# A change to a kernel

A Trainium2 kernel in Tile. Each change is traced through the code before it is run; then its result is given, and at the end why.

## The inputs

From the reference program:

~~~python
D_MODEL = 1024
BATCH = 1
SEQ = 256
DEPTH = 2
HEAD_DIM = 64
Q_BLOCK = 128
NSA_HEADS = 8
NSA_KV_HEADS = 2
CMP_LEN = 32
CMP_STRIDE = 16
CMP_HIDDEN = 256
SLC_LEN = 64
SLC_TOPN = 16
NSA_WINDOW = 512
FORCE_SCORE = 1e4
SB_HEADS = 4
SWA_HEADS = 4
SWA_KV_HEADS = 2
SWA_WINDOW = 128
NUM_BUCKETS = 32
MAX_DISTANCE = 128
N_BIAS_HEADS = NSA_HEADS + SWA_HEADS
D_FF = 2816
NORM_EPS = 1e-6
NEG_INF = -1e30
N_BRANCHES = 3
SPLIT_SIZES = (
    NSA_HEADS * HEAD_DIM,
    NSA_KV_HEADS * HEAD_DIM, NSA_KV_HEADS * HEAD_DIM,
    NSA_KV_HEADS * HEAD_DIM, NSA_KV_HEADS * HEAD_DIM,
    NSA_KV_HEADS * HEAD_DIM, NSA_KV_HEADS * HEAD_DIM,
    3 * NSA_HEADS,
    SB_HEADS * HEAD_DIM, SB_HEADS * HEAD_DIM, SB_HEADS * HEAD_DIM,
    SWA_HEADS * HEAD_DIM, SWA_KV_HEADS * HEAD_DIM, SWA_KV_HEADS * HEAD_DIM,
    N_BRANCHES * D_MODEL,
)
D_IN = sum(SPLIT_SIZES)
SPLIT_POINTS = tuple(int(p) for p in np.cumsum(SPLIT_SIZES)[:-1])
GRID_W = 64
CTX_LEN = 256
EPS = 1e-6
def setup_inputs(seed=0):
    out = dict(first_inputs(seed))
    for name, value in second_inputs(seed + 1).items():
        if name != "x":
            out[name + "_2"] = value
    return out
def setup_inputs(seed=0):
    import zlib
    import numpy as np
    out = dict(_drawn_inputs(seed))
    spreads = {}
    factors = {'ffn1_norm': 3.906,
     'mix_norm': 3.49,
     'nsa_q_norm': 8.0,
     'nsa_k_norm': 8.0,
     'swa_q_norm': 8.0,
     'swa_k_norm': 8.0,
     'swa_sinks': 62.592,
     'ffn2_norm': 4.733,
     'norm_mix_g_2': 4.305,
     'norm_mlp_g_2': 25.041,
     'hy_conv_b_2': 4.547,
     'attn_sink_2': 8.0,
     'final_g_2': 20.576,
     'ret_log_rate_2': 27.712,
     'od_w_in_2': 8.0,
     'od_w_out_2': 8.0}
    for name, (base, spread) in spreads.items():
        noise = np.random.default_rng([zlib.crc32(name.encode()), seed]).standard_normal(out[name].shape)
        drawn = base * np.exp(spread * noise) if base else spread * noise
        out[name] = jnp.asarray(drawn.astype(out[name].dtype))
    for name, factor in factors.items():
        out[name] = (out[name] * factor).astype(out[name].dtype)
    return out
~~~

## The kernel

This version passes the check below. Parts that the changes do not touch are left out, as marked.

~~~python
import math
from contextlib import ExitStack
import numpy as np
import concourse.bacc as bacc
import concourse.bass as bass
import concourse.tile as tile
from concourse import mybir
from concourse.bass_utils import run_bass_kernel_spmd
F32 = mybir.dt.float32
F32R = mybir.dt.float32r
AF = mybir.ActivationFunctionType
ALU = mybir.AluOpType
AX = mybir.AxisListType
PS = bass.MemoryType.PSUM
DRAM = bass.MemoryType.DRAM
D = 1024
S = 256
F1 = 2816
F2 = 4096
NEG = -1e30
EPS = 1e-6
L = 256
NAT = 5
FFN_MORE = dict(wraw=3, whi=1, wlo=1)
MIX_MORE = dict(whi=1)
def consts():
    c = {}
    p = np.arange(128)
    c["ident"] = np.eye(128, dtype=np.float32)
    i = np.arange(384)
# ... lines 31 to 48 left out
    t = np.arange(S)
# ... lines 50 to 75 left out
class Net:
# ... lines 77 to 84 left out
        self.tp = pool("tp", 4, space=PS)
# ... lines 86 to 96 left out
    def setup(self):
# ... lines 98 to 100 left out
        self.x = self.act.tile([128, 2, D], F32, name="x")
# ... lines 102 to 108 left out
        ps = self.tp.tile([128, 16], F32, name="tp")
# ... lines 110 to 146 left out
        ps = self.tp.tile([128, 2, 128], F32, name="tp")
# ... lines 148 to 167 left out
    def gain(self, name, l):
        if name == "ffn1_norm":
            return self.v0[:, 8 * l:8 * l + 8]
        r = self.vrow[name] + 8 * l
        return self.va[:, r:r + 8]
    def wtile(self, name, shape):
        own = {"wraw": 4, "whi": 3, "wlo": 3}[name]
        more = self.more.get(name, 0)
# ... lines 176 to 179 left out
        self.more_pool, self.more, self.turn = pool, k, {}
# ... lines 181 to 195 left out
    def gemm(self, lhs, nk, src, c0, cn, nt, k_base=0, mid=None, done=None, skew=(False, False)):
# ... lines 197 to 228 left out
    def gemm_t(self, hT, nk, src, c0, cn, tok, skew=False):
# ... lines 230 to 280 left out
            ps = self.tp.tile([128, 2, 256], F32, name="tp")
# ... lines 282 to 311 left out
                ps = self.tp.tile([128, 2, 256], F32, name="tp")
# ... lines 313 to 322 left out
            ps = self.tp.tile([128, 2, 128], F32, name="tp")
# ... lines 324 to 342 left out
    def residual(self, x, lhs, nk, src, f, nxt=None):
# ... lines 344 to 351 left out
    def ffn(self, x, pre, wg, wu, wd, nxt, hook):
        nc, tc = self.nc, self.tc
        lhs, r = pre[1]()
        with tc.tile_pool(name="ffn", bufs=2) as fp:
# ... lines 356 to 359 left out
            for c0 in range(0, F1, 512):
                cn = min(512, F1 - c0)
                nb = cn // 128
                g = self.gemm(lhs, 8, wg, c0, cn, 2)
                u = self.gemm(lhs, 8, wu, c0, cn, 2)
                for t in range(2):
                    sg = fp.tile([128, 512], F32, name="sg")
                    nc.scalar.activation(sg[:, :cn], g[t][:, :cn], AF.Silu, scale=r[:, t:t + 1])
# ... lines 368 to 370 left out
                    ps = self.tp.tile([128, 4, 128], F32, name="tp")
                    for b in range(nb):
                        nc.tensor.transpose(ps[:, b], av[:, b * 128:b * 128 + 128], self.ident)
                    sl = (slice(None), slice(c0 // 128, c0 // 128 + nb), slice(t * 128, t * 128 + 128))
                    nc.scalar.copy(ahi[sl], ps[:, :nb])
                    nc.vector.tensor_sub(alo[sl], ps[:, :nb], ahi[sl].bitcast(F32))
# ... lines 377 to 384 left out
    def bias_strips(self):
# ... lines 386 to 388 left out
        with self.tc.tile_pool(name="bs", bufs=1) as bp:
# ... lines 390 to 395 left out
            ps = self.tp.tile([128, 512], F32, name="tp")
# ... lines 397 to 400 left out
            nc.gpsimd.dma_start(self.bscratch, once.rearrange("(o h) i -> o (h i)", o=1).to_broadcast([128, 12 * 384]))
    def strip(self, pool, h0):
        t = pool.tile([128, 4, 256], F32, name="strip", bufs=2)
# ... lines 404 to 407 left out
    def head_stats(self, mp, src, n, r):
        nc = self.nc
        ss = self.sm.tile([128, 2, 8], F32, name="hs")
        for t in range(2):
            sq = self.act.tile([128, 8, 64], F32, name="junk", bufs=2)
            nc.scalar.activation(sq[:, :n], src[:, t].rearrange("p (h d) -> p h d", d=64), AF.Square)
            nc.vector.tensor_reduce(ss[:, t, :n], sq[:, :n], axis=AX.X, op=ALU.add)
        ms = self.sm.tile([128, 2, 8], F32, name="hm")
        nc.vector.tensor_scalar(ms[:, :, :n], ss[:, :, :n], 1.0 / 64, EPS, op0=ALU.mult, op1=ALU.add)
        nc.gpsimd.tensor_tensor(r, ms[:, :, :n],
                                self.mhalf[:, :2 * n].rearrange("p (t h) -> p t h", t=2), op=ALU.pow)
    def nat(self, mp, w, c0, cn, lhs, r, name):
# ... lines 420 to 422 left out
        for t in range(2):
            nc.scalar.activation(o[:, t, :cn], acc[t][:, :cn], AF.Copy, scale=r[:, t:t + 1])
        return o[:, :, :cn]
    def normed_q(self, mp, src, n, gain, name):
# ... lines 427 to 430 left out
        nc.vector.tensor_mul(v, v, r[:, :, :n, None].to_broadcast([128, 2, n, 64]))
        qT = mp.tile([128, n // 2, 256], F32, name=name, bufs=1)
        for i in range(0, n // 2, 2):
            ps = self.tp.tile([128, 2, 256], F32, name="tp")
# ... lines 435 to 438 left out
            nc.scalar.activation(qT[:, i:i + 2], ps, AF.Copy, scale=gain)
        return qT
    def normed_k(self, mp, src, name):
# ... lines 442 to 444 left out
        kd = mp.tile([128, 2, 2, 2, 64], F32, name="kdup", bufs=1)
        for j in range(2):
            for t in range(2):
                nc.vector.tensor_mul(kd[:, t, :, j], src[:, t].rearrange("p (g d) -> p g d", d=64),
                                     r[:, t, :2, None].to_broadcast([128, 2, 64]))
        return kd
    def put_halves(self, dst0, dst1, ps, gain):
        nc = self.nc
        nc.scalar.activation(dst0, ps[0:64], AF.Copy, scale=gain[0:64])
# ... lines 454 to 467 stand in the diff
        return hi, lo
    def compress(self, mp, kv1, l, out):
        nc, a = self.nc, self.a
        A = self.act.tile([128, 2, 2, 128], F32, name="junk", bufs=2)
        ide = self.ident.rearrange("p (i two) -> p two i", two=2)
        for kv in range(2):
            ps = self.tp.tile([128, 2, 2, 64], F32, name="tp")
# ... lines 475 to 479 left out
            nc.scalar.copy(A[:, kv].rearrange("p g (t i) -> p g t i", t=2), ps)
        B = mp.tile([128, 16, 2, 2, 16], F32, name="nat", bufs=NAT)
        nc.gpsimd.memset(B, 0.0)
        for j in range(16):
            pos = self.vb[:, 36 + l * 16 + j:37 + l * 16 + j]
            nc.vector.tensor_scalar(B[:, j, :, :, 0:15], A[:, :, :, j:j + 113:8], pos, None, op0=ALU.add)
        hp = self.tp.tile([128, 256], F32, name="tp")
        w2 = mp.tile([128, 2, 2, 64], F32, name="cw2", bufs=1)
        for kv, n in enumerate("kv"):
            nc.gpsimd.dma_start(w2[:, kv], a["nsa_cmp_%s_w2" % n][l].rearrange("(h p) m -> p h m", p=128))
        def part(kv, q):
# ... lines 491 to 493 left out
            for jj in range(4):
                j = q * 4 + jj
                c = 32 * (2 * (j % 2) + kv)
                nc.tensor.matmul(hp[c:c + 32], B[:, j, kv].rearrange("p g n -> p (g n)"), raw[:, jj],
                                 start=j < 2, stop=j >= 14)
        def finish():
            hs = mp.tile([128, 256], F32, name="chs", bufs=1)
            nc.scalar.copy(hs, hp)
            pt = self.tp.tile([128, 2, 2, 32], F32, name="tp")
# ... lines 503 to 505 left out
            nc.scalar.activation(th, pt, AF.Tanh, scale=0.5)
            hid = mp.tile([128, 2, 2, 32], F32, name="chid", bufs=1)
            nc.vector.scalar_tensor_tensor(hid, th, 1.0, pt, op0=ALU.add, op1=ALU.mult)
            po = self.tp.tile([32, 2, 64], F32, name="tp")
# ... lines 510 to 513 left out
            nc.scalar.activation(c, po, AF.Copy, scale=0.5)
# ... lines 515 to 519 left out
            nc.vector.tensor_scalar(ms[:32, :1], ss[:32, :1], 1.0 / 64, EPS, op0=ALU.mult, op1=ALU.add)
            r = self.sm.tile([128, 32], F32, name="rs")
            nc.gpsimd.tensor_tensor(r[:32, :1], ms[:32, :1], self.mhalf[:32, :1], op=ALU.pow)
            kd = mp.tile([32, 2, 64], F32, name="ckd", bufs=1)
            for j in range(2):
                nc.vector.tensor_scalar(kd[:, j], kc, r[:32, 0:1], None, op0=ALU.mult)
            ps = self.tp.tile([128, 2, 16], F32, name="tp")
            nc.tensor.transpose(ps.rearrange("p g n -> p (g n)"), kd.rearrange("p j d -> p (j d)"), self.ident[:32, :32])
            kn = self.va[:, self.vrow["nsa_k_norm"] + l:self.vrow["nsa_k_norm"] + l + 1]
            self.put_halves(self.KC[0:64, :, 0], self.KC[64:128, :, 1], ps, kn)
            out.append(vc)
        return [lambda kv=kv, q=q: part(kv, q) for q in range(4) for kv in range(2)] + [finish]
    def key_tiles(self, kd, dst, gain):
        nc = self.nc
        for g in range(2):
            ps = self.tp.tile([128, 2, 128], F32, name="tp")
# ... lines 536 to 542 stand in the diff
    def nsa(self, mp, t, g, qT, strip, sc, vs, vw, vc, gates, yhi, ylo):
        nc = self.nc
        nk = 128 * (t + 1)
        nb = t + 1
        tok = slice(t * 128, t * 128 + 128)
        S = mp.tile([128, 4, 2, nk], F32, name="big", bufs=4)
        for pr in range(2):
# ... lines 550 to 563 stand in the diff
        psc = self.tp.tile([128, 2, 32], F32, name="tp")
        for pr in range(2):
            nc.tensor.matmul(psc[:, pr], qT[:, 2 * g + pr, tok], self.KC[:, g].rearrange("p h n -> p (h n)"), start=True, stop=True)
        C = mp.tile([128, 4, 16], F32, name="C", bufs=2)
        nc.vector.scalar_tensor_tensor(C, psc.rearrange("p a (h n) -> p (a h) n", n=16), 0.125, sc[:, t], op0=ALU.mult, op1=ALU.add)
        mx = self.sm.tile([128, 12], F32, name="mx")
        nc.vector.tensor_reduce(mx[:, 0:4], C, axis=AX.X, op=ALU.max)
        nc.vector.tensor_reduce(mx[:, 4:12].rearrange("p (h b) -> p h b", b=2), S, axis=AX.X, op=ALU.max)
        nm = self.sm.tile([128, 12], F32, name="nm")
        nc.vector.tensor_scalar(nm, mx, -1.0, None, op0=ALU.mult)
        sm = self.sm.tile([128, 12], F32, name="sme")
        nc.vector.tensor_tensor(C, C, nm[:, 0:4, None].to_broadcast([128, 4, 16]), op=ALU.add)
        nc.scalar.activation(C, C, AF.Exp)
        nc.vector.tensor_reduce(sm[:, 0:4], C, axis=AX.X, op=ALU.add)
        for hl in range(4):
            for b in range(2):
                i = 4 + 2 * hl + b
                nc.scalar.activation(S[:, hl, b], S[:, hl, b], AF.Exp, bias=nm[:, i:i + 1], accum_out=sm[:, i:i + 1])
# ... lines 582 to 586 left out
        pc = self.PC[:, g]
        nc.vector.tensor_mul(pc[:, :, g], C, w[:, 0:4, None].to_broadcast([128, 4, 16]))
        for hl in range(4):
            for b in range(2):
                i = 4 + 2 * hl + b
                nc.vector.tensor_scalar(S[:, hl, b], S[:, hl, b], w[:, i:i + 1], None, op0=ALU.mult)
        PT = mp.tile([128, 2 * nb, 4, 128], F32, name="big", bufs=4)
        per = 4 // (2 * nb)
        for h0 in range(0, 4, per):
            ps = self.tp.tile([128, per, 2 * nb, 128], F32, name="tp")
            for j in range(per):
                for b in range(2):
                    for kb in range(nb):
                        nc.tensor.transpose(ps[:, j, b * nb + kb], S[:, h0 + j, b, kb * 128:kb * 128 + 128], self.ident)
            dst = PT[:, :, h0:h0 + per].rearrange("p b h t -> p h b t")
            if (h0 // per) % 2 == 0:
                nc.scalar.copy(dst, ps)
            else:
                nc.vector.tensor_copy(dst, ps)
        psc = self.tp.tile([32, 4, 128], F32, name="tp")
        for hl in range(4):
            nc.tensor.transpose(psc[:, hl], pc[:, hl].rearrange("p g n -> p (g n)"), self.ident)
        pcT = mp.tile([32, 4, 128], F32, name="pcT", bufs=1)
        nc.scalar.copy(pcT, psc)
        y = self.tp.tile([128, 2, 128], F32, name="tp")
        for e in range(2):
            o = y[64 * e:64 * e + 64]
            nc.tensor.matmul(o, vc, pcT[:, e::2], start=True, stop=False)
            for b, v in ((0, vs), (1, vw)):
                for kb in range(nb):
                    nc.tensor.matmul(o, v[:, kb, g * 64:g * 64 + 64], PT[:, b * nb + kb, e::2], start=False,
                                     stop=b == 1 and kb == nb - 1)
        self.put_split(yhi[:, 2 * g:2 * g + 2, tok], ylo[:, 2 * g:2 * g + 2, tok], y)
    def stick(self, mp, skT, sv, yhi, ylo):
        nc = self.nc
        Z = mp.tile([128, 4, 384], F32, name="big", bufs=4)
        neg = self.sbneg[:, None, :].to_broadcast([128, 2, 128])
# ... lines 624 to 634 stand in the diff
        nc.scalar.activation(E, E, AF.Exp, scale=-1.0)
        nc.scalar.activation(E, E, AF.Ln, bias=1.0)
        nc.vector.scalar_tensor_tensor(E, Z, 0.0, E, op0=ALU.max, op1=ALU.add)
        for pr in range(2):
            h = slice(2 * pr, 2 * pr + 2)
            ps = self.tp.tile([128, 2, 256], F32, name="tp")
            nc.tensor.matmul(ps, self.tri, E[:, h, 0:256], start=True, stop=False)
            nc.tensor.matmul(ps[:, :, 128:256], self.ones, E[:, h, 256:384], start=False, stop=True)
            nc.vector.tensor_sub(Z[:, h, 0:256], Z[:, h, 0:256], ps)
        ps = self.tp.tile([128, 4, 128], F32, name="tp")
        nc.tensor.matmul(ps, self.tri, E[:, :, 256:384], start=True, stop=True)
        nc.vector.tensor_sub(Z[:, :, 256:384], Z[:, :, 256:384], ps)
        nc.scalar.activation(Z, Z, AF.Exp)
        y = self.tp.tile([128, 2, 256], F32, name="tp")
        for pr in range(2):
            for e in range(2):
                h = 2 * pr + e
                o = y[64 * e:64 * e + 64, pr]
                nc.tensor.matmul(o, sv[:, 0, h * 64:h * 64 + 64], Z[:, h, 0:256], start=True, stop=False)
                nc.tensor.matmul(o[:, 128:256], sv[:, 1, h * 64:h * 64 + 64], Z[:, h, 256:384], start=False, stop=True)
        self.put_split(yhi[:, 4:6], ylo[:, 4:6], y)
    def swa(self, mp, t, wqT, strip, wv, sink, yhi, ylo):
        nc = self.nc
        nb = t + 1
        nk = 128 * nb
        tok = slice(t * 128, t * 128 + 128)
        S = mp.tile([128, 4, nk], F32, name="big", bufs=4)
# ... lines 662 to 673 stand in the diff
            nc.vector.tensor_scalar(S[:, h], S[:, h], w[:, h:h + 1], None, op0=ALU.mult)
        PT = mp.tile([128, nb, 4, 128], F32, name="big", bufs=4)
        per = 4 // nb
        for h0 in range(0, 4, per):
            ps = self.tp.tile([128, per, nb, 128], F32, name="tp")
            for j in range(per):
                for kb in range(nb):
                    nc.tensor.transpose(ps[:, j, kb], S[:, h0 + j, kb * 128:kb * 128 + 128], self.ident)
            nc.scalar.copy(PT[:, :, h0:h0 + per].rearrange("p b h t -> p h b t"), ps)
        y = self.tp.tile([128, 2, 128], F32, name="tp")
        for pr in range(2):
            for e in range(2):
                for kb in range(nb):
                    nc.tensor.matmul(y[64 * e:64 * e + 64, pr], wv[:, kb, pr * 64:pr * 64 + 64], PT[:, kb, 2 * pr + e],
                                     start=kb == 0, stop=kb == nb - 1)
        self.put_split(yhi[:, 6:8, tok], ylo[:, 6:8, tok], y)
    def softmax_sink(self, S, rows, sink):
        nc = self.nc
        mx = self.sm.tile([128, 4], F32, name="smx")
        nc.vector.tensor_reduce(mx, S, axis=AX.X, op=ALU.max)
        nc.vector.tensor_tensor(mx, mx, sink, op=ALU.max)
        nm = self.sm.tile([128, 4], F32, name="snm")
        nc.vector.tensor_scalar(nm, mx, -1.0, None, op0=ALU.mult)
        sm = self.sm.tile([128, 4], F32, name="ssm")
        for h, row in enumerate(rows):
# ... lines 699 to 705 left out
        return w
    def mixer(self, x, l, pre, nxt):
        nc, tc, a = self.nc, self.tc, self.a
        lhs, r = pre[1]()
        gain = lambda n: self.va[:, self.vrow[n] + l:self.vrow[n] + l + 1]
# ... lines 711 to 723 stand in the diff
            skT = mp.tile([128, 2, 256], F32, name="skT")
            for i in range(2):
                ps = self.tp.tile([128, 2, 256], F32, name="tp")
                for j in range(2):
# ... lines 728 to 742 stand in the diff
            strips = [self.strip(mp, 0), self.strip(mp, 4)]
            sc = mp.tile([128, 2, 2, 4, 16], F32, name="sc")
            nc.gpsimd.memset(sc, NEG)
            for g in range(2):
                nc.vector.tensor_copy(sc[:, g, 0, :, 0:7], strips[g][:, :, 159:256:16])
                nc.vector.tensor_copy(sc[:, g, 1, :, 0:15], strips[g][:, :, 31:256:16])
            q = self.nat(mp, w, 0, 512, lhs, r, "q")
# ... lines 750 to 757 stand in the diff
            nc.vector.tensor_scalar(gates[:, 0, 0], gates[:, 0, 0], self.rowvalid, None, op0=ALU.mult)
            self.drain_fill()
            for g in range(2):
                for t in range(2):
                    self.nsa(mp, t, g, qT, strips[g], sc[:, g], kv1[:, :, 384:512], kv2[:, :, 128:256], vc[0], gates, yhi, ylo)
            bg = {}
            def gate(b, h):
                acc = self.gemm(lhs, 8, w, 2584 + b * 1024 + h * 512, 512, 2)
                g = mp.tile([128, 2, 512], F32, name="nat", bufs=NAT)
                r2 = mp.tile([128, 2], F32, name="rhalf", bufs=2)
                nc.vector.tensor_scalar(r2, r[:, :2], 0.5, None, op0=ALU.mult)
# ... lines 769 to 775 stand in the diff
                acc = self.gemm(lambda kt, t: (yhi[:, kt, t * 128:t * 128 + 128], ylo[:, kt, t * 128:t * 128 + 128]),
                                nk, src, h * 512, 512, 2, k_base=k0)
                g = bg.pop((b, h))
                for t in range(2):
                    m = M[:, t, h * 512:h * 512 + 512]
                    if b == 1:
                        nc.vector.scalar_tensor_tensor(m, g[:, t], 1.0, acc[t], op0=ALU.add, op1=ALU.mult)
                    else:
                        nc.vector.scalar_tensor_tensor(g[:, t], g[:, t], 1.0, acc[t], op0=ALU.add, op1=ALU.mult)
# ... lines 785 to 793 left out
            mhi = mp.tile([128, 8, 256], F32R, name="yhi")
            mlo = mp.tile([128, 8, 256], F32R, name="ylo")
            for h in range(2):
                self.split_T(M, h, None, mhi, mlo)
# ... lines 798 to 802 left out
    def ada_setup(self):
# ... lines 804 to 806 left out
        nc.scalar.activation(th, cv, AF.Tanh, scale=0.5)
        nc.vector.tensor_scalar(th, th, 1.0, 0.5, op0=ALU.add, op1=ALU.mult)
        self.cT = self.const.tile([128, 8, 32], F32, name="cT")
        nc.vector.memset(self.cT, 0.0)
        for tok in range(2):
            nc.vector.tensor_mul(self.cT[:, :, tok], cv[:, tok * 8:tok * 8 + 8], th[:, tok * 8:tok * 8 + 8])
        self.mods = [self.dram.tile([2, 6 * D], F32, name="mods%d" % i) for i in range(2)]
    def ada(self, i, grp):
# ... lines 815 to 817 left out
        def step(kt, hf):
            if kt == 0 and hf == 0:
                st["ps"] = self.tp.tile([128, 512], F32, name="tp")
                st["bias"] = bias = self.ffp.tile([128, 512], F32, name="adab", bufs=1)
                nc.gpsimd.memset(bias, 0.0)
                for c in range(4):
                    n0 = (grp * 4 + c) * 512
                    nc.gpsimd.dma_start(bias[32 * c:32 * c + 2], a["ada_b_2"][i:i + 1, n0:n0 + 512].to_broadcast([2, 512]))
# ... lines 826 to 840 left out
    def mod_columns(self, i):
# ... lines 842 to 844 left out
        ps = self.tp.tile([128, 96], F32, name="tp")
# ... lines 846 to 848 left out
        for kind, n in ((1, "norm_mix_g_2"), (4, "norm_mlp_g_2")):
            r = self.vrow[n] + 8 * i
            for t in range(2):
                nc.vector.scalar_tensor_tensor(m[:, t, kind], m[:, t, kind], 1.0, self.va[:, r:r + 8],
                                               op0=ALU.add, op1=ALU.mult)
        return m
    def mod_row(self, pool, i, tok, kind, name):
        t = pool.tile([128, D], F32, name=name) if pool else name
        self.nc.gpsimd.dma_start(t, self.mods[i][tok:tok + 1, kind * D:kind * D + D].to_broadcast([128, D]))
# ... lines 858 to 863 left out
    def sine(self, pool, arg):
# ... lines 865 to 868 left out
        nc.vector.tensor_scalar(k, k, magic, None, op0=ALU.add)
        nc.vector.tensor_scalar(k, k, -magic, None, op0=ALU.add)
        c1 = 6.28125
        nc.vector.scalar_tensor_tensor(arg, k, -c1, arg, op0=ALU.mult, op1=ALU.add)
        nc.vector.scalar_tensor_tensor(arg, k, -(2 * math.pi - c1), arg, op0=ALU.mult, op1=ALU.add)
# ... lines 874 to 876 left out
    def hyena_filter(self):
# ... lines 878 to 880 left out
        with tc.tile_pool(name="hyf", bufs=1) as hp:
            zT = self.load_to(hp, eng=nc.gpsimd, src=a["c_hyz"], shape=[33, 256], name="hyz")
            tn = self.load_to(hp, eng=nc.gpsimd, src=a["c_hyt"], shape=[128, 2], name="hyt")
            w1 = self.load_to(hp, eng=nc.gpsimd, src=a["hy_w1_2"][0], shape=[33, 64], name="hyw1")
            w2 = self.load_to(hp, eng=nc.gpsimd, src=a["hy_w2_2"][0], shape=[64, 64], name="hyw2")
            w3 = self.load_to(hp, eng=nc.gpsimd, src=a["hy_w3_2"][0], shape=[64, 1024], name="hyw3")
            dec = self.load_to(hp, eng=nc.gpsimd, src=a["hy_decay_2"].rearrange("l two d -> l (two d)").to_broadcast([128, 1024]), shape=[128, 1024], name="hydec")
            dft = self.load_to(hp, eng=nc.gpsimd, src=a["c_dft"].rearrange("(t p) r f -> p t r f", p=128), shape=[128, 2, 2, 256], name="dft")
            prev, w = zT, w1
            for i, b in ((0, 68), (1, 69)):
                ps = self.tp.tile([64, 256], F32, name="tp")
                nc.tensor.matmul(ps, w, prev, start=True, stop=True)
                arg = hp.tile([64, 256], F32, name="hyarg%d" % i)
                nc.vector.tensor_scalar(arg, ps, self.vb[0:64, b:b + 1], self.vb[0:64, 70:71], op0=ALU.add, op1=ALU.mult)
                self.sine(hp, arg)
                prev, w = arg, w2
            nc.scalar.activation(dec, dec, AF.Abs)
            h = hp.tile([128, 2, 2, 512], F32, name="hyh")
            ex = hp.tile([128, 2, 2, 512], F32, name="hyex")
            for t in range(2):
                nc.scalar.activation(ex[:, t].rearrange("p r d -> p (r d)"), dec, AF.Exp, scale=tn[:, t:t + 1])
                for r in range(2):
                    ps = self.tp.tile([128, 512], F32, name="tp")
# ... lines 904 to 907 left out
            ps = self.tp.tile([128, 4], F32, name="tp")
            parts = [(t, r) for t in range(2) for r in range(2)]
            for c in range(4):
                for n, (t, r) in enumerate(parts):
# ... lines 912 to 921 left out
            pr = self.tp.tile([1, 512], F32, name="tp")
            for c in range(4):
                nc.tensor.matmul(pr[:, c * 128:c * 128 + 128], n2[:, c:c + 1], self.ident, start=True, stop=True)
            nc.vector.tensor_add(h[0:1, 0, 0], h[0:1, 0, 0], pr)
# ... lines 926 to 928 left out
            H = hp.tile([128, 2, 2, 512], F32, name="hyh")
            for f in range(2):
                for r in range(2):
                    ps = self.tp.tile([128, 512], F32, name="tp")
                    for t in range(2):
                        nc.tensor.matmul(ps, dft[:, t, r, f * 128:f * 128 + 128], ex[:, t, r], start=t == 0, stop=t == 1)
                    nc.scalar.copy(H[:, f, r], ps)
            nc.gpsimd.dma_start(self.Hd, H)
    def even(self, x, ctx, hT, m, new_hT):
# ... lines 938 to 941 left out
        with tc.tile_pool(name="even", bufs=1) as ep:
            big = lambda: ep.tile([128, 4, 512], F32, name="b8", bufs=5)
            yhi = ep.tile([128, 8, 512], F32R, name="yhi")
            ylo = ep.tile([128, 8, 512], F32R, name="ylo")
            sink = self.load_to(ep, a["attn_sink_2"].to_broadcast([128, 8]), [128, 8], "sink2")
            rope = self.load_to(ep, a["c_rope2"].rearrange("(t p) c f i -> p t c f i", p=128), [128, 2, 2, 2, 16], "rope2")
            band = self.load_to(ep, a["c_band"], [128, 2, 128], "band")
            kv = ep.tile([128, 4, 256], F32, name="kv")
            acc = self.gemm(lhs, 8, w, 2048, 256, 4, skew=(True, False))
            for t in range(4):
                nc.scalar.copy(kv[:, t], acc[t][:, :256])
            q = big()
            acc = self.gemm(lhs, 8, w, 1536, 512, 4)
            for t in range(4):
                nc.scalar.copy(q[:, t], acc[t])
            def rotate(v, nh, t):
                v = v.rearrange("p (h f two i) -> p h f two i", h=nh, f=2, two=2)
                x1, x2 = v[:, :, :, 0], v[:, :, :, 1]
                cos, sin = (rope[:, t, c, None].to_broadcast([128, nh, 2, 16]) for c in range(2))
# ... lines 961 to 966 left out
                nc.vector.tensor_sub(x1, x1, t1)
                nc.vector.tensor_add(x2, x2, t2)
            for t in range(2):
                rotate(kv[:, 2 + t, 0:128], 2, t)
                rotate(q[:, 2 + t], 8, t)
# ... lines 972 to 985 stand in the diff
                for t in range(4):
                    nc.tensor.transpose(ps[:, t * 128:t * 128 + 128], q[:, t, i * 128:i * 128 + 128], self.ident)
                nc.scalar.copy(qT[:, i], ps)
            def attend(t):
                nb = 2 if t < 2 else 4
                nk = 128 * nb
                tok = slice(t * 128, t * 128 + 128)
                o = self.tp.tile([128, 8, 64], F32, name="tp")
                wt = self.sm.tile([128, 8], F32, name="aw")
                for i in range(4):
                    g = i // 2
                    S = ep.tile([128, 2, nk], F32, name="b4", bufs=4)
# ... lines 998 to 1011 stand in the diff
                            rows.append(ps)
                    sk = sink[:, 2 * i:2 * i + 2]
                    nm = self.sm.tile([128, 2], F32, name="anm")
                    nc.vector.scalar_tensor_tensor(nm, mx, 0.125, sk, op0=ALU.mult, op1=ALU.max)
                    nc.vector.tensor_scalar(nm, nm, -1.0, None, op0=ALU.mult)
                    sm = self.sm.tile([128, 2], F32, name="asm")
                    for hp in range(2):
                        nc.scalar.activation(S[:, hp], rows[hp], AF.Exp, bias=nm[:, hp:hp + 1], scale=0.125, accum_out=sm[:, hp:hp + 1])
# ... lines 1020 to 1023 left out
                    PT = ep.tile([128, nb, 2, 128], F32, name="b4", bufs=4)
                    per = 4 // nb
                    for h0 in range(0, 2, per):
                        ps = self.tp.tile([128, per, nb, 128], F32, name="tp")
                        for j in range(per):
                            for kb in range(nb):
                                nc.tensor.transpose(ps[:, j, kb], S[:, h0 + j, kb * 128:kb * 128 + 128], self.ident)
                        dst = PT[:, :, h0:h0 + per].rearrange("p b h t -> p h b t")
                        if h0 == 0:
                            nc.scalar.copy(dst, ps)
                        else:
                            nc.vector.tensor_copy(dst, ps)
                    for e in range(2):
                        for kb in range(nb):
                            nc.tensor.matmul(o[:, 2 * i + e], PT[:, kb, e], kv[:, kb, 128 + g * 64:192 + g * 64],
                                             start=kb == 0, stop=kb == nb - 1)
                nc.vector.reciprocal(wt, wt)
                y = self.act.tile([128, 8, 64], F32, name="junk", bufs=2)
                nc.vector.tensor_mul(y, o, wt[:, :, None].to_broadcast([128, 8, 64]))
                y = y.rearrange("p h d -> p (h d)")
                ps = self.tp.tile([128, 4, 128], F32, name="tp")
                for i in range(4):
                    nc.tensor.transpose(ps[:, i], y[:, i * 128:i * 128 + 128], self.ident)
                self.put_split(yhi[:, 4:8, tok], ylo[:, 4:8, tok], ps)
            def conv(part):
                out = big()
                accs = self.gemm_t(hT, 8, w, part * 512, 512, slice(0, 512))
                for i, acc in enumerate(accs):
# ... lines 1052 to 1054 left out
                    nc.scalar.activation(out[:, i], acc, AF.Identity, scale=tap[1], bias=self.va[:, b:b + 1])
                    o = out[:, i].rearrange("p (s t) -> p s t", s=2)
                    u = acc.rearrange("p (s t) -> p s t", s=2)
                    nc.vector.scalar_tensor_tensor(o[:, :, 1:], u[:, :, :255], tap[0], o[:, :, 1:], op0=ALU.mult, op1=ALU.add)
                    nc.vector.scalar_tensor_tensor(o[:, :, :255], u[:, :, 1:], tap[2], o[:, :, :255], op0=ALU.mult, op1=ALU.add)
# ... lines 1060 to 1067 left out
            for t in range(4):
                ps = self.tp.tile([128, 512], F32, name="tp")
                for i in range(4):
                    nc.tensor.transpose(ps[:, i * 128:i * 128 + 128], z[:, i, t * 128:t * 128 + 128], self.ident)
                nc.scalar.copy(zn[:, t], ps)
# ... lines 1073 to 1075 left out
            both = ep.tile([128, 2, 2, 2, 256], F32, name="b8", bufs=5)
# ... lines 1077 to 1079 left out
            H = self.load_to(ep, self.Hd, [128, 2, 2, 512], "b8", bufs=5)
            for s in range(2):
                Y = []
                for f in range(2):
                    Yf = ep.tile([128, 2, 512], F32, name="b4", bufs=4)
                    Y.append(Yf)
                    zz = []
                    for r in range(2):
# ... lines 1088 to 1090 left out
                        zz.append(ps)
# ... lines 1092 to 1099 left out
                for cp in range(2):
# ... lines 1101 to 1111 left out
                    sl = (slice(None), slice(2 * cp, 2 * cp + 2), slice(s * 256, s * 256 + 256))
                    self.put_split(yhi[sl], ylo[sl], tmp)
            gt = ep.tile([128, 2, D], F32, name="b8", bufs=5)
            ga = [self.mod_row(None, 0, tok, 2, gt[:, tok]) for tok in range(2)]
            ylhs = lambda kt, t: (yhi[:, kt, t * 128:t * 128 + 128], ylo[:, kt, t * 128:t * 128 + 128])
# ... lines 1117 to 1121 left out
    def out_gated(self, x, ctx, lhs, nk, src, rows, pres=None, new_hT=None):
# ... lines 1123 to 1143 left out
    def mlp(self, x, ctx, hT, i, make_pres=None, new_hT=None):
# ... lines 1145 to 1150 left out
        with tc.tile_pool(name="mlp", bufs=1) as mp:
            rows = [self.mod_row(mp, i, tok, 5, "gm%d" % tok) for tok in range(2 if ctx is not None else 1)]
# ... lines 1153 to 1173 left out
    def odd(self, x, hT, m, new_hT):
# ... lines 1175 to 1179 left out
        with tc.tile_pool(name="odd", bufs=1) as op:
            yhi = op.tile([128, 16, 256], F32R, name="yhi")
            ylo = op.tile([128, 16, 256], F32R, name="ylo")
# ... lines 1183 to 1220 left out
                    st = op.tile([128, 512], F32, name="strip", bufs=2)
# ... lines 1222 to 1229 left out
                        ps = self.tp.tile([128, 2, 256], F32, name="tp")
# ... lines 1231 to 1245 left out
                        o = self.tp.tile([128, 512], F32, name="tp")
# ... lines 1247 to 1259 left out
                    ps = self.tp.tile([128, 4, 128], F32, name="tp")
# ... lines 1261 to 1271 left out
    def second(self, x, hT, m0, out):
        nc, tc, a = self.nc, self.tc, self.a
        new_hT = self.new_hT
        with tc.tile_pool(name="h2", bufs=1) as hp:
# ... lines 1276 to 1297 left out
def body(nc, tc, a, out, stage=None):
    with ExitStack() as ctx:
        net = Net(ctx, nc, tc, a)
        x = net.x
        net.hp = ctx.enter_context(tc.tile_pool(name="hp", bufs=1))
        with tc.tile_pool(name="b1", bufs=1) as net.b1:
# ... lines 1304 to 1306 left out
            for l in range(2):
# ... lines 1308 to 1314 left out
                with tc.tile_pool(name="pre", bufs=1) as pp:
# ... lines 1316 to 1348 left out
~~~

## The check

Each version is built for the chip and then run in the instruction-level simulator with its race detector on. The run must end, and the outputs must be finite and agree with the reference within bounds. A version can fail by a data race, a semaphore race, a deadlock, NaN or inf, wrong values, a read of memory that it has not written, or a refusal by the build. The simulator fills memory that was never written with NaN and refuses most reads of bytes that still belong to an earlier tile. Tile gives a tile its slot at its first write; tiles of one tag take their slots in the order in which the code first writes them, while other ready work may be reordered; a deadlock over slots is found when the kernel is built.

## Change 1, to the kernel above

~~~diff
--- before.py
+++ after.py
@@ -454,14 +454,16 @@
         nc.vector.tensor_scalar(dst1, ps[64:128], gain[64:128], None, op0=ALU.mult)
     def mixer_consts(self):
         nc = self.nc
-        K = self.hp.tile([128, 4096], F32, name="hB")
-        self.KT = K[:, 0:2048].rearrange("p (g b h k) -> p g b h k", g=2, b=2, h=2)
-        self.KS = K[:, 2048:3072].rearrange("p (g h k) -> p g h k", g=2, h=2)
-        self.SQ = K[:, 3072:4096].rearrange("p (g h k) -> p g h k", g=2, h=2)
         self.KC = self.b1.tile([128, 2, 2, 16], F32, name="KC")
         self.PC = self.b1.tile([128, 2, 4, 2, 16], F32, name="PC")
-        for t in (K, self.KC, self.PC):
+        for t in (self.KC, self.PC):
             nc.gpsimd.memset(t, 0.0)
+    def mixer_tiles(self):
+        K = self.hp.tile([128, 4096], F32, name="hB")
+        self.KT = K[:, 0:1024].rearrange("p (g b k) -> p g b k", g=2, b=2)
+        self.KS = K[:, 1024:1536].rearrange("p (g k) -> p g k", g=2)
+        self.SQ = K[:, 1536:2048].rearrange("p (i k) -> p i k", i=2)
+        return K[:, 2048:4096].rearrange("p (t d) -> p t d", t=2)
     def new_hT(self):
         hi = self.hp.tile([128, 8, 512], F32R, name="hA")
         lo = self.hp.tile([128, 8, 512], F32R, name="hB")
@@ -536,7 +538,10 @@
             for t in range(2):
                 nc.tensor.transpose(ps[:, t], kd[:, t, g].rearrange("p j d -> p (j d)"), self.ident)
             ps = ps.rearrange("p t k -> p (t k)")
-            self.put_halves(dst(0, 64, g, 0), dst(64, 128, g, 1), ps, gain)
+            if g:
+                nc.vector.tensor_scalar(dst(g), ps, gain, None, op0=ALU.mult)
+            else:
+                nc.scalar.activation(dst(g), ps, AF.Copy, scale=gain)
     def put_split(self, hi, lo, src):
         self.nc.scalar.copy(hi, src)
         self.nc.vector.tensor_sub(lo, src, hi.bitcast(F32))
@@ -550,14 +555,17 @@
             q = qT[:, 2 * g + pr, tok]
             if t == 0:
                 ps = self.tp.tile([128, 2, 2, 128], F32, name="tp")
-                nc.tensor.matmul(ps, q, self.KT[:, g, :, :, 0:128], start=True, stop=True)
+                for hp in range(2):
+                    e = slice(64 * hp, 64 * hp + 64)
+                    nc.tensor.matmul(ps[:, hp], q[e], self.KT[e, g, :, 0:128], start=True, stop=True)
                 for b in range(2):
                     nc.vector.scalar_tensor_tensor(S[:, 2 * pr:2 * pr + 2, b], ps[:, :, b], 0.125, strip[:, 2 * pr:2 * pr + 2, 128:256],
                                                    op0=ALU.mult, op1=ALU.add)
             else:
                 for hp in range(2):
                     ps = self.tp.tile([128, 2, 256], F32, name="tp")
-                    nc.tensor.matmul(ps, q, self.KT[:, g, hp], start=True, stop=True)
+                    e = slice(64 * hp, 64 * hp + 64)
+                    nc.tensor.matmul(ps, q[e], self.KT[e, g], start=True, stop=True)
                     hl = 2 * pr + hp
                     nc.vector.scalar_tensor_tensor(S[:, hl], ps, 0.125, strip[:, hl:hl + 1, 0:256].to_broadcast([128, 2, 256]),
                                                    op0=ALU.mult, op1=ALU.add)
@@ -624,11 +632,15 @@
         for pr in range(2):
             z = Z[:, 2 * pr:2 * pr + 2]
             ps = self.tp.tile([128, 2, 256], F32, name="tp")
-            nc.tensor.matmul(ps, skT[:, pr, 0:128], self.SQ[:, pr], start=True, stop=True)
+            for hp in range(2):
+                e = slice(64 * hp, 64 * hp + 64)
+                nc.tensor.matmul(ps[:, hp], skT[e, pr, 0:128], self.SQ[e, pr], start=True, stop=True)
             nc.vector.tensor_add(z[:, :, 0:128], ps[:, :, 0:128], neg)
             nc.scalar.copy(z[:, :, 128:256], ps[:, :, 128:256])
             ps = self.tp.tile([128, 2, 128], F32, name="tp")
-            nc.tensor.matmul(ps, skT[:, pr, 128:256], self.SQ[:, pr, :, 128:256], start=True, stop=True)
+            for hp in range(2):
+                e = slice(64 * hp, 64 * hp + 64)
+                nc.tensor.matmul(ps[:, hp], skT[e, pr, 128:256], self.SQ[e, pr, 128:256], start=True, stop=True)
             nc.vector.tensor_add(z[:, :, 256:384], ps, neg)
         E = mp.tile([128, 4, 384], F32, name="big", bufs=4)
         nc.scalar.activation(E, Z, AF.Abs)
@@ -662,12 +674,16 @@
         if t == 0:
             ps = self.tp.tile([128, 4, 128], F32, name="tp")
             for pr in range(2):
-                nc.tensor.matmul(ps[:, 2 * pr:2 * pr + 2], wqT[:, pr, tok], self.KS[:, pr, :, 0:128], start=True, stop=True)
+                for hp in range(2):
+                    e = slice(64 * hp, 64 * hp + 64)
+                    nc.tensor.matmul(ps[:, 2 * pr + hp], wqT[e, pr, tok], self.KS[e, pr, 0:128], start=True, stop=True)
             nc.vector.scalar_tensor_tensor(S, ps, 0.125, strip[:, :, 128:256], op0=ALU.mult, op1=ALU.add)
         else:
             for pr in range(2):
                 ps = self.tp.tile([128, 2, 256], F32, name="tp")
-                nc.tensor.matmul(ps, wqT[:, pr, tok], self.KS[:, pr], start=True, stop=True)
+                for hp in range(2):
+                    e = slice(64 * hp, 64 * hp + 64)
+                    nc.tensor.matmul(ps[:, hp], wqT[e, pr, tok], self.KS[e, pr], start=True, stop=True)
                 nc.vector.scalar_tensor_tensor(S[:, 2 * pr:2 * pr + 2], ps, 0.125, strip[:, 2 * pr:2 * pr + 2], op0=ALU.mult, op1=ALU.add)
         w = self.softmax_sink(S, [S[:, h] for h in range(4)], sink)
         for h in range(4):
@@ -711,13 +727,14 @@
         w = a["w_in"][l]
         with tc.tile_pool(name="mix", bufs=1) as mp:
             self.more_weights(mp, **MIX_MORE)
+            M = self.mixer_tiles()
             sink = mp.tile([128, 4], F32, name="sink")
             nc.sync.dma_start(sink, a["swa_sinks"][l:l + 1].to_broadcast([128, 4]))
             yhi = mp.tile([128, 8, 256], F32R, name="yhi")
             ylo = mp.tile([128, 8, 256], F32R, name="ylo")
             kv1 = self.nat(mp, w, 512, 512, lhs, r, "kv1")
             kd = self.normed_k(mp, kv1[:, :, 256:384], "kd")
-            self.key_tiles(kd, lambda p0, p1, g, hp: self.KT[p0:p1, g, hp, 0], gain("nsa_k_norm"))
+            self.key_tiles(kd, lambda g: self.KT[:, g, 0], gain("nsa_k_norm"))
             vc = []
             self.fill, self.every = self.compress(mp, kv1, l, vc), 2
             sqk = self.nat(mp, w, 1304, 512, lhs, r, "sqk")
@@ -728,15 +745,15 @@
                     for t in range(2):
                         nc.tensor.transpose(ps[:, j, t * 128:t * 128 + 128], sqk[:, t, i * 256 + j * 128:i * 256 + j * 128 + 128], self.ident)
                 if i == 0:
-                    nc.scalar.copy(self.SQ[0:64, :, 0], ps[0:64])
-                    nc.vector.tensor_copy(self.SQ[64:128, :, 1], ps[64:128])
+                    nc.vector.tensor_copy(self.SQ, ps)
                 else:
                     nc.scalar.activation(skT, ps, AF.Copy, scale=0.125)
             svq = self.nat(mp, w, 1816, 512, lhs, r, "svq")
+            self.stick(mp, skT, svq[:, :, 0:256], yhi, ylo)
             wqT = self.normed_q(mp, svq[:, :, 256:512], 4, gain("swa_q_norm"), "wqT")
             wkv = self.nat(mp, w, 2328, 256, lhs, r, "wkv")
             kd = self.normed_k(mp, wkv[:, :, 0:128], "kd")
-            self.key_tiles(kd, lambda p0, p1, g, hp: self.KS[p0:p1, g, hp], gain("swa_k_norm"))
+            self.key_tiles(kd, lambda g: self.KS[:, g], gain("swa_k_norm"))
             ws = self.strip(mp, 8)
             for t in range(2):
                 self.swa(mp, t, wqT, ws, wkv[:, :, 128:256], sink, yhi, ylo)
@@ -750,8 +767,7 @@
             qT = self.normed_q(mp, q, 8, gain("nsa_q_norm"), "qT")
             kv2 = self.nat(mp, w, 1024, 280, lhs, r, "kv2")
             kd = self.normed_k(mp, kv2[:, :, 0:128], "kd")
-            self.key_tiles(kd, lambda p0, p1, g, hp: self.KT[p0:p1, g, hp, 1], gain("nsa_k_norm"))
-            self.stick(mp, skT, svq[:, :, 0:256], yhi, ylo)
+            self.key_tiles(kd, lambda g: self.KT[:, g, 1], gain("nsa_k_norm"))
             gates = mp.tile([128, 2, 3, 8], F32, name="gates")
             nc.scalar.activation(gates.rearrange("p t b h -> p t (b h)"), kv2[:, :, 256:280], AF.Tanh, scale=0.5)
             nc.vector.tensor_scalar(gates, gates, 1.0, 0.5, op0=ALU.add, op1=ALU.mult)
@@ -769,7 +785,6 @@
                 for t in range(2):
                     nc.scalar.activation(g[:, t], acc[t], AF.Tanh, scale=r2[:, t:t + 1])
                 bg[b, h] = g
-            M = mp.tile([128, 2, D], F32, name="M")
             ups = ((a["w_up_nsa"][l], 0, 4), (a["w_up_sb"][l], 4, 2), (a["w_up_swa"][l], 6, 2))
             def merge(b, h):
                 src, k0, nk = ups[b]
@@ -972,14 +987,12 @@
             kd = ep.tile([128, 4, 2, 2, 64], F32, name="b4", bufs=4)
             for t in range(4):
                 nc.vector.tensor_copy(kd[:, t], kv[:, t, 0:128].rearrange("p (g one d) -> p g one d", g=2, one=1).to_broadcast([128, 2, 2, 64]))
-            KA = ep.tile([128, 2, 2, 512], F32, name="KA")
-            nc.gpsimd.memset(KA, 0.0)
+            KA = ep.tile([128, 2, 512], F32, name="KA")
             for g in range(2):
                 ps = self.tp.tile([128, 512], F32, name="tp")
                 for t in range(4):
                     nc.tensor.transpose(ps[:, t * 128:t * 128 + 128], kd[:, t, g].rearrange("p j d -> p (j d)"), self.ident)
-                nc.scalar.copy(KA[0:64, g, 0], ps[0:64])
-                nc.vector.tensor_copy(KA[64:128, g, 1], ps[64:128])
+                (nc.vector.tensor_copy if g else nc.scalar.copy)(KA[:, g], ps)
             qT = big()
             for i in range(4):
                 ps = self.tp.tile([128, 512], F32, name="tp")
@@ -998,14 +1011,17 @@
                     mx = self.sm.tile([128, 2], F32, name="amx")
                     if nb == 2:
                         ps = self.tp.tile([128, 2, 256], F32, name="tp")
-                        nc.tensor.matmul(ps, qT[:, i, tok], KA[:, g, :, 0:256], start=True, stop=True)
+                        for hp in range(2):
+                            e = slice(64 * hp, 64 * hp + 64)
+                            nc.tensor.matmul(ps[:, hp], qT[e, i, tok], KA[e, g, 0:256], start=True, stop=True)
                         nc.vector.tensor_reduce(mx, ps, axis=AX.X, op=ALU.max)
                         rows = [ps[:, 0], ps[:, 1]]
                     else:
                         rows = []
                         for hp in range(2):
                             ps = self.tp.tile([128, 512], F32, name="tp")
-                            nc.tensor.matmul(ps, qT[:, i, tok], KA[:, g, hp], start=True, stop=True)
+                            e = slice(64 * hp, 64 * hp + 64)
+                            nc.tensor.matmul(ps, qT[e, i, tok], KA[e, g], start=True, stop=True)
                             blk = ps[:, 384:512] if t == 2 else ps[:, 256:384]
                             nc.vector.tensor_add(blk, blk, band[:, t - 2])
                             nc.vector.tensor_reduce(mx[:, hp:hp + 1], ps, axis=AX.X, op=ALU.max)
~~~

### Trace

1. The hunks, in order.
- H1 `mixer_consts`/`mixer_tiles`: `K` (tag "hB", pool `hp`) is now allocated per mixer call and its memset is gone. `KT` takes columns 0:1024, `KS` 1024:1536, `SQ` 1536:2048, and `M` 2048:4096.
- H2 `key_tiles`: one full 128-partition write of `dst(g)` replaces `put_halves`.
- H3 `nsa`: K=64 matmuls on `e`. At t=0 both go into one "tp" tile; at t=1 there is one tile per `hp`.
- H4 `stick`: two pairs of K=64 matmuls, each pair into one "tp" tile.
- H5 `swa`: four K=64 matmuls into one tile at t=0, two per tile at t=1.
- H6 `mixer`: calls `mixer_tiles`, new lambda for `KT[:, g, 0]`.
- H7: `SQ` written by one copy, `stick` moved earlier, new lambda for `KS`.
- H8: lambda for `KT[:, g, 1]`, old `stick` call removed.
- H9: `M` tile removed from `mp`.
- H10 `even`: `KA` halves to [128,2,512], memset removed, one copy per g.
- H11 `attend`: K=64 matmuls, one shared tile for nb=2, one tile each for nb=4.

2. Is every byte of `K` written before it is read, now that the memset is gone? `KT` is 2·2·256 = 1024 columns. `key_tiles` writes `dst(g)` from `ps` as [128, 256] for g = 0, 1. The first call fills b=0 (columns 0:256 and 512:768), the third fills b=1 (256:512 and 768:1024), and both precede the `nsa` loop. `KS[:, g]` is filled by the second call just before `swa`. `SQ` is filled by `nc.vector.tensor_copy(self.SQ, ps)` at i=0, before `stick`. For `M`, the branch `b == 1` overwrites `m`; the order of the `merge` calls is left out. No printed read of `K` lacks a writer.

3. Are the values the same? `kd` holds each key twice along j, so after the transpose partitions 0:64 and 64:128 both hold K^T of group g. `qT[:, 2g+pr]` holds two heads, one per half. Before, the zero halves masked the other head; now `q[e]` with `KT[e, ...]` selects it directly. In `nsa` at t=0 the old rhs `KT[:, g, :, :, 0:128]` was ordered (hp, b, k), giving `ps[:, hp, b]`. The new `ps[:, hp]` is [128,2,128] from rhs [64, b=2, 128], the same layout. `gain` was already used on both halves. In `stick`, `SQ[e, pr]` is head 2pr+hp of the query, matched with `skT[e, pr]`. The products agree.

4. Does the "hB" slot deadlock? `K` shares the tag with `lo` of `new_hT`, and `hp` has `bufs=1`. Previously `K` lived across both layers, so no other "hB" tile could be first written inside that span. Now there is one `K` per layer, each released after `split_T` reads `M`, before the next mixer's first `key_tiles` write. The lifetimes are shorter and sequential. Size is 16 KiB in both uses.

5. Does moving `stick` break the slot counts? It needs `skT`, `SQ` and `svq[:, :, 0:256]`, all written above the new call. Its tiles `Z` and `E` take 2 of the 4 "big" slots, before `swa` asks for any. `svq` is now released sooner, which lowers the pressure on "nat" (NAT=5). For "tp" with 4 slots, `hp` of `compress` may still be live; `stick` needs each other tile only until its direct readers finish, and none of those readers waits for a later "tp" tile. When the fill steps run is decided in lines left out. No cycle appears in the printed lines.

6. Are the K=64 operands legal? Both `lhsT` and `rhs` start at partition 0 for hp=0 and at 64 for hp=1, and the output starts at partition 0. The Trainium skill, "TensorE: Matmul & The Clock Gate", states that the row position follows the start partition of the operands, at 0, 32, 64 or 96. So hp=0 runs in row tile (0,0) and hp=1 in row tile (64,0). Outputs are at most 512 fp32 columns. The instructions are legal, and the two of a pair sit in different row tiles.

7. Do the written-bits lose data? Every new matmul has `start=True, stop=True`. The second clears the bank's bits but not the data, and nothing accumulates afterwards onto the first half. VectorE and ScalarE read the data regardless of the bits. Values survive.

8. Do two row tiles write one bank at once? Take `stick`, now the first attention part of layer 0, at pr=0. `ps` is [128,2,256] fp32, 2048 bytes, exactly one bank. hp=0 writes bytes 0:1024 on partitions 0:128 from rows 0:64. hp=1 writes bytes 1024:2048 on the same partitions from rows 64:128. They are neighbours on the TensorE queue:
`nc.tensor.matmul(ps[:, hp], skT[e, pr, 0:128], self.SQ[e, pr], start=True, stop=True)`.
The same page states that matmuls start and end in program order, but that those in distinct row groups run concurrently, a few nanoseconds apart. The Trainium skill, "PSUM — Partial Sum Buffer", states that different row tiles cannot access the same bank at the same time, that software must synchronise them, and that such writes into one bank and quadrant raise the collision error. What orders the pair? The byte ranges are disjoint, so there is no data dependency. Tile gives two TensorE instructions queue order only, which does not keep different row tiles apart. Both read the same already-written `skT` and `SQ`, so no wait on another engine falls between them. No printed line closes this. It is a PSUM bank conflict in all four quadrants.

9. The other places, briefly.
- `stick`, second tile [128,2,128], 1024 bytes in one bank: the same conflict, and again at pr=1, the last trip.
- `swa` t=0: four matmuls into one 2048-byte tile, rows alternating 0, 64, 0, 64, at byte offsets 0, 512, 1024, 1536. Conflict. At t=1 each pr tile takes a pair. Conflict.
- `nsa` t=0: [128,2,2,128] is one bank, halves at 0 and 1024. Conflict for each g and pr. At t=1 each `hp` allocates its own tile, so the two live tiles lie in different banks and the place is clean.
- `attend` nb=2: a pair into one [128,2,256] tile, for i = 0 to 3. Conflict. nb=4 has a tile per `hp` and is clean.
- The unchanged `y[64 * e:64 * e + 64]` matmuls differ in column tile and output partitions, not in row tile, so they are a different and permitted case.

10. `KA` and space. `KA[:, g]` is written whole from a [128,512] `ps` for both g before `attend`, by a single engine per tile, so the removed memset leaves no gap. The removed memsets take away only their write-after-write waits. SBUF use falls by 8 KiB in "mix" and 4 KiB in "even".

11. Weighing. Written-before-read, values, slots, operand legality and space all close on the printed lines, so the build should go through. The conflict of step 8 is structural: the pair is unordered on every schedule, and it recurs in `swa`, `nsa` and `attend`. The first one met should be the pr=0 pair in `stick` of layer 0. The forecast is a data race in the form of a PSUM bank conflict between two row tiles.

Verdict before the run: it fails with a data race (chance of passing: 12 in 100).

### Result

The version failed with a data race.

~~~text
PsumBankConflict: PSUM bank conflict (core 0): PE WRITE(tp_2169) and the earlier PE WRITE(tp_2169) both use PSUM bank 6, partitions 0-31, and nothing orders them: the earlier instruction is PE instruction #1173 and engine PE is only synchronized with PE instructions through #1127. PSUM collision: two Tensor Engine matmuls from different row tiles (stationary operands at SBUF partitions 0 and 64, tiling mode 64x128) write the same PSUM bank quadrant (partitions 0-127 and 0-127) without ordering. The PE array runs different row tiles of one tiling mode concurrently; on trn2 this is NRT error 1004 (PSUM_COLLISION) at 4 or more fp32 columns per matmul and silently wrong sums at 1-2 columns.
Prior Instruction I-2170 :  PE Matmult out=[dt.float32@tp_2169_set:[[512, 128], [1, 256]]] in=[dt.float32@hB_1828_set+1536:[[4096, 64], [1, 256]], dt.float32@skT_2066_set:[[512, 64], [1, 128]]] start_tensor_calc=True stop_tensor_calc=True tile_size=(64, 128) tile_position=(0, 0) 
Current Instruction I-2171 :  PE Matmult out=[dt.float32@tp_2169_set+256:[[512, 128], [1, 256]]] in=[dt.float32@hB_1828_set+263680:[[4096, 64], [1, 256]], dt.float32@skT_2066_set+32768:[[512, 64], [1, 128]]] start_tensor_calc=True stop_tensor_calc=True tile_size=(64, 128) tile_position=(64, 0)  update:S[PE_49]+=2
~~~

## Trying a fix

Step 8 found it: PE #1173 (I-2170) and I-2171 are `stick`'s pair into `tp_2169`, bank 6, stationary operands at partitions 0 and 64, columns 0:256 and 256:512. A repair needs one PSUM tile per row tile; the shared places of step 9 need it too.

~~~diff
--- before.py
+++ after.py
@@ -555,10 +555,10 @@
             q = qT[:, 2 * g + pr, tok]
             if t == 0:
-                ps = self.tp.tile([128, 2, 2, 128], F32, name="tp")
                 for hp in range(2):
+                    ps = self.tp.tile([128, 2, 128], F32, name="tp")
                     e = slice(64 * hp, 64 * hp + 64)
-                    nc.tensor.matmul(ps[:, hp], q[e], self.KT[e, g, :, 0:128], start=True, stop=True)
-                for b in range(2):
-                    nc.vector.scalar_tensor_tensor(S[:, 2 * pr:2 * pr + 2, b], ps[:, :, b], 0.125, strip[:, 2 * pr:2 * pr + 2, 128:256],
+                    nc.tensor.matmul(ps, q[e], self.KT[e, g, :, 0:128], start=True, stop=True)
+                    hl = 2 * pr + hp
+                    nc.vector.scalar_tensor_tensor(S[:, hl], ps, 0.125, strip[:, hl:hl + 1, 128:256].to_broadcast([128, 2, 128]),
                                                    op0=ALU.mult, op1=ALU.add)
             else:
@@ -629,18 +629,17 @@
         nc = self.nc
         Z = mp.tile([128, 4, 384], F32, name="big", bufs=4)
-        neg = self.sbneg[:, None, :].to_broadcast([128, 2, 128])
         for pr in range(2):
             z = Z[:, 2 * pr:2 * pr + 2]
-            ps = self.tp.tile([128, 2, 256], F32, name="tp")
             for hp in range(2):
                 e = slice(64 * hp, 64 * hp + 64)
-                nc.tensor.matmul(ps[:, hp], skT[e, pr, 0:128], self.SQ[e, pr], start=True, stop=True)
-            nc.vector.tensor_add(z[:, :, 0:128], ps[:, :, 0:128], neg)
-            nc.scalar.copy(z[:, :, 128:256], ps[:, :, 128:256])
-            ps = self.tp.tile([128, 2, 128], F32, name="tp")
+                ps = self.tp.tile([128, 256], F32, name="tp")
+                nc.tensor.matmul(ps, skT[e, pr, 0:128], self.SQ[e, pr], start=True, stop=True)
+                nc.vector.tensor_add(z[:, hp, 0:128], ps[:, 0:128], self.sbneg)
+                nc.scalar.copy(z[:, hp, 128:256], ps[:, 128:256])
             for hp in range(2):
                 e = slice(64 * hp, 64 * hp + 64)
-                nc.tensor.matmul(ps[:, hp], skT[e, pr, 128:256], self.SQ[e, pr, 128:256], start=True, stop=True)
-            nc.vector.tensor_add(z[:, :, 256:384], ps, neg)
+                ps = self.tp.tile([128, 128], F32, name="tp")
+                nc.tensor.matmul(ps, skT[e, pr, 128:256], self.SQ[e, pr, 128:256], start=True, stop=True)
+                nc.vector.tensor_add(z[:, hp, 256:384], ps, self.sbneg)
         E = mp.tile([128, 4, 384], F32, name="big", bufs=4)
         nc.scalar.activation(E, Z, AF.Abs)
@@ -673,17 +672,18 @@
         S = mp.tile([128, 4, nk], F32, name="big", bufs=4)
         if t == 0:
-            ps = self.tp.tile([128, 4, 128], F32, name="tp")
+            for hp in range(2):
+                ps = self.tp.tile([128, 2, 128], F32, name="tp")
+                e = slice(64 * hp, 64 * hp + 64)
+                for pr in range(2):
+                    nc.tensor.matmul(ps[:, pr], wqT[e, pr, tok], self.KS[e, pr, 0:128], start=True, stop=True)
+                nc.vector.scalar_tensor_tensor(S[:, hp::2], ps, 0.125, strip[:, hp::2, 128:256], op0=ALU.mult, op1=ALU.add)
+        else:
             for pr in range(2):
                 for hp in range(2):
+                    ps = self.tp.tile([128, 256], F32, name="tp")
                     e = slice(64 * hp, 64 * hp + 64)
-                    nc.tensor.matmul(ps[:, 2 * pr + hp], wqT[e, pr, tok], self.KS[e, pr, 0:128], start=True, stop=True)
-            nc.vector.scalar_tensor_tensor(S, ps, 0.125, strip[:, :, 128:256], op0=ALU.mult, op1=ALU.add)
-        else:
-            for pr in range(2):
-                ps = self.tp.tile([128, 2, 256], F32, name="tp")
-                for hp in range(2):
-                    e = slice(64 * hp, 64 * hp + 64)
-                    nc.tensor.matmul(ps[:, hp], wqT[e, pr, tok], self.KS[e, pr], start=True, stop=True)
-                nc.vector.scalar_tensor_tensor(S[:, 2 * pr:2 * pr + 2], ps, 0.125, strip[:, 2 * pr:2 * pr + 2], op0=ALU.mult, op1=ALU.add)
+                    nc.tensor.matmul(ps, wqT[e, pr, tok], self.KS[e, pr], start=True, stop=True)
+                    h = 2 * pr + hp
+                    nc.vector.scalar_tensor_tensor(S[:, h], ps, 0.125, strip[:, h], op0=ALU.mult, op1=ALU.add)
         w = self.softmax_sink(S, [S[:, h] for h in range(4)], sink)
         for h in range(4):
@@ -1011,10 +1011,11 @@
                     mx = self.sm.tile([128, 2], F32, name="amx")
                     if nb == 2:
-                        ps = self.tp.tile([128, 2, 256], F32, name="tp")
+                        rows = []
                         for hp in range(2):
+                            ps = self.tp.tile([128, 256], F32, name="tp")
                             e = slice(64 * hp, 64 * hp + 64)
-                            nc.tensor.matmul(ps[:, hp], qT[e, i, tok], KA[e, g, 0:256], start=True, stop=True)
-                        nc.vector.tensor_reduce(mx, ps, axis=AX.X, op=ALU.max)
-                        rows = [ps[:, 0], ps[:, 1]]
+                            nc.tensor.matmul(ps, qT[e, i, tok], KA[e, g, 0:256], start=True, stop=True)
+                            nc.vector.tensor_reduce(mx[:, hp:hp + 1], ps, axis=AX.X, op=ALU.max)
+                            rows.append(ps)
                     else:
                         rows = []
~~~

No bank now takes unordered writes from both row tiles: a tile of tag "tp" holds one row half, and its slot is reused only after its readers. `swa` at t=0 puts two matmuls in a bank, both from one row tile. `attend` holds `o` and two score tiles, as its nb=4 branch already did, within four slots. The risk is a tile held by a left-out line, or a fault that the early stop hid, likely around "hB"; both seem smaller. Chance of passing: 86 in 100.

The patched version passed the check.

The run confirms the cure in the simulator (the patched version was not run on a chip): each half's score matmuls write a tile of their own. It puts no ordering wait inside a pair, though the second tile may have to wait for a free slot, and it gives up the shared tiles with their joint evacuations. The splits in `nsa`, `swa` and `attend` were not tested alone. "a tile of tag "tp" holds one row half" is true of the split score tiles but not of every "tp" tile: `psc` and `y` in `nsa` take K=128 matmuls. "A repair needs one PSUM tile per row tile" is too strong: an ordering wait would serve too.

## Why change 1 failed

The rule comes from the message and agrees with the Trainium skill, "PSUM — Partial Sum Buffer": matmuls from different row tiles of one tiling mode must not write the same bank and quadrant without ordering. The original kernel used one K=128 matmul against zero-padded halves, so these lines had no second row tile.

A chip would be harmed: at 256 columns per matmul, both sources give error 1004.

The trace in hindsight. Step 8 decided it, naming the exact pair and cause.

Step 10 is false in "take away only their write-after-write waits": the old K=128 matmuls read zero halves that only the memsets wrote, so read-after-write waits went too. This is harmless, since those halves no longer exist.

Step 2 (order of `merge`), step 4 (other "hB" tiles) and step 5 (fill steps) rested on left-out lines, so step 11 is false where it says that written-before-read and slots "all close on the printed lines". The patched version built, so it has no slot deadlock. It keeps the memset removal, `M` inside `K` and the moved `stick`, which settles step 2 and the operand pairing of step 3 in the simulator. The `ps[:, hp]` layout of step 3 was replaced, so that run does not test it.

The further conflicts of step 9 were not run in the failing version, which stopped at the first; the patched version has none of them.

To carry over. When matmuls run in different row tiles of one tiling mode, as when a K=128 matmul is split into matmuls whose operands start at partitions 0 and 64, check that no two of these row tiles write the same PSUM bank and quadrant with nothing ordering them. A PSUM tile for each row tile, or a wait between the writes, meets the rule; disjoint columns of one bank do not.
